# A change to a kernel

A Trainium2 kernel in raw Bass. Each change is traced through the code before it is run; then its result is given, and at the end why.

## The inputs

From the reference program:

~~~python
D_MODEL = 1024
BATCH = 1
SEQ = 1024
DEPTH = 2
DEC_BATCH = 8
DEC_SEQ = 4
PAST_LEN = 512
PAGE_SIZE = 128
N_MIXERS = 2
N_ATTN_LAYERS = (DEPTH + 1) // 2
N_CONV_LAYERS = DEPTH // 2
N_HEADS = 16
HEAD_DIM = D_MODEL // N_HEADS
N_KV_HEADS = 4
ROT_DIM = HEAD_DIM // 4
ROPE_THETA = 500000.0
IDX_HEADS = 8
IDX_DIM = 64
TOPK_MAX = 256
Q_BLOCK = 128
CONV_WIDTH = 3
D_FF = -(-8 * D_MODEL // (3 * 256)) * 256
EPS = 1e-6
Q_COLS = N_HEADS * HEAD_DIM
KV_COLS = N_KV_HEADS * HEAD_DIM
IQ_COLS = IDX_HEADS * IDX_DIM
ATTN_IN = Q_COLS + 2 * KV_COLS + IQ_COLS + IDX_DIM + IDX_HEADS
kernel_name = "dsa_shortconv_adaln_hybrid_step"
_drawn_inputs = setup_inputs
def setup_inputs(seed: int = 0) -> dict:
    key = jax.random.key(seed)
    ks = jax.random.split(key, 24)
    n_pages = PAST_LEN // PAGE_SIZE
    n_phys = (5 * DEC_BATCH * n_pages + 3) // 4
    def nrm(k, shape, scale=1.0):
        return scale * jax.random.normal(k, shape, jnp.float32)
    page_table = jax.random.permutation(ks[8], n_phys)[:DEC_BATCH * n_pages]
    page_table = page_table.reshape(DEC_BATCH, n_pages).astype(jnp.int32)
    return {
        "x_prompt": nrm(ks[0], (BATCH, SEQ, D_MODEL)),
        "x_sample": nrm(ks[1], (DEC_BATCH, DEC_SEQ, D_MODEL)),
        "c_prompt": nrm(ks[2], (BATCH, D_MODEL)),
        "c_sample": nrm(ks[3], (DEC_BATCH, D_MODEL)),
        "cache_k": nrm(ks[4], (N_ATTN_LAYERS, n_phys, PAGE_SIZE, N_KV_HEADS, HEAD_DIM)),
        "cache_v": nrm(ks[5], (N_ATTN_LAYERS, n_phys, PAGE_SIZE, N_KV_HEADS, HEAD_DIM)),
        "cache_kidx": nrm(ks[6], (N_ATTN_LAYERS, n_phys, PAGE_SIZE, IDX_DIM)),
        "state_conv": nrm(ks[7], (N_CONV_LAYERS, DEC_BATCH, CONV_WIDTH - 1, D_MODEL)),
        "page_table": page_table,
        "ada_w": nrm(ks[9], (DEPTH, D_MODEL, 6 * D_MODEL), 0.5 * D_MODEL ** -0.5),
        "ada_b": nrm(ks[10], (DEPTH, 6 * D_MODEL), 0.02),
        "norm1_g": 1.0 + nrm(ks[11], (DEPTH, D_MODEL), 0.02),
        "norm2_g": 1.0 + nrm(ks[12], (DEPTH, D_MODEL), 0.02),
        "final_g": 1.0 + nrm(ks[13], (D_MODEL,), 0.02),
        "attn_w_in": nrm(ks[14], (N_ATTN_LAYERS, D_MODEL, ATTN_IN), D_MODEL ** -0.5),
        "attn_w_out": nrm(ks[15], (N_ATTN_LAYERS, Q_COLS, D_MODEL), Q_COLS ** -0.5),
        "conv_w_in": nrm(ks[16], (N_CONV_LAYERS, D_MODEL, 3 * D_MODEL), D_MODEL ** -0.5),
        "conv_k": nrm(ks[17], (N_CONV_LAYERS, CONV_WIDTH, D_MODEL), CONV_WIDTH ** -0.5),
        "conv_w_out": nrm(ks[18], (N_CONV_LAYERS, D_MODEL, D_MODEL), D_MODEL ** -0.5),
        "ffn_w_gu": nrm(ks[19], (DEPTH, D_MODEL, 2 * D_FF), D_MODEL ** -0.5),
        "ffn_w_down": nrm(ks[20], (DEPTH, D_FF, D_MODEL), D_FF ** -0.5),
    }
def setup_inputs(seed=0):
    import zlib
    import numpy as np
    out = dict(_drawn_inputs(seed))
    spreads = {}
    factors = {'norm2_g': 6.551, 'final_g': 2.712, 'state_conv': 2.874}
    for name, (base, spread) in spreads.items():
        noise = np.random.default_rng([zlib.crc32(name.encode()), seed]).standard_normal(out[name].shape)
        drawn = base * np.exp(spread * noise) if base else spread * noise
        out[name] = __import__('jax').numpy.asarray(drawn.astype(out[name].dtype))
    for name, factor in factors.items():
        out[name] = (out[name] * factor).astype(out[name].dtype)
    return out
~~~

## The kernel

This version passes the check below. Parts that the changes do not touch are left out, as marked.

~~~python
import itertools
from collections import namedtuple
from contextlib import ExitStack
import concourse.bass as bass
from concourse import mybir
F32 = mybir.dt.float32
F32R = mybir.dt.float32r
BF16 = mybir.dt.bfloat16
I32 = mybir.dt.int32
ACT = mybir.ActivationFunctionType
ALU = mybir.AluOpType
AX_X = mybir.AxisListType.X
P = 128
D = 1024
KT = D // P
SEQ = 1024
NB = 8
DS = 4
NS = NB * DS
T = SEQ + NS
# ... lines 21 to 31 left out
EPS = 1e-6
SC = 64 ** -0.5
ISC = 64 ** -0.5 * 8 ** -0.5
NEG = -3e38
BIG = 1e30
WR = 4
# ... lines 38 to 53 left out
ORDER = (16, 8, 9, 10, 11, 12, 14, 15, 13, 0, 1, 2, 3, 4, 5, 6, 7)
# ... lines 55 to 78 left out
    at = [0.5 * x for i, b in enumerate(ends) for x in (2 * b - (7 if i in V_ITEMS else 10), 2 * b)]
# ... lines 80 to 83 left out
W_RING, A_RING, RING_FREE = {}, {}, {}
# ... lines 85 to 109 left out
H = T // 4
GS = 2 * H
LAST = SEQ - GS
ORD = (1, 2, 6, 5, 7, 3, 4)
T_AT = {4: 0, 5: 1, 6: 2, 1: 3, 7: 4, 2: 5, 3: 6}
LOADED = {1: 0, 2: 1, 6: 2, 5: 2, 7: 3, 3: 3, 4: 3}
QUARTER = ((0, 0), (0, 0), (0, 1), (1, 1), (1, 1), (0, 1), (1, 0))
WB = 1768
HALF = 7 * 2 * 4 * H
AREA = {"raw": WB, "ring": WB + 4096, "tA": WB + 8192, "sums": WB + 9248, "tB": WB + 10272, "t12": WB + 11328,
# ... lines 120 to 139 left out
ITEMS = []
PREP, RING, SLOT, DONE = [], [], {}, []
_res = 0
for _f, _name in enumerate(PHASES):
    for _stage, _kind, _at, _e, _groups in outline(_name):
        _n, _k = len(ITEMS), 7 if _stage in "UD" else 4
        ITEMS.append(Item(_n, _f, _stage, _kind, _at, _e, _groups, len(PREP), None if _stage == "Z" else len(RING), _res))
        for _pos in range(_k):
            if _stage != "Z":
# ... lines 149 to 154 stand in the diff
IN_PHASE = [[it for it in ITEMS if it.phase == f] for f in range(3)]
U_ITEMS = [[it for it in p if it.stage in "CU"] for p in IN_PHASE]
# ... lines 157 to 162 left out
PREP_AT = {}
for _it in ITEMS:
    if _it.stage in "CUD":
        for _pos in range(4 if _it.stage == "C" else 7):
# ... lines 167 to 179 left out
    it, pos = ITEMS[PREP[p][0]], PREP[p][1]
    if it.stage not in "CU":
# ... lines 182 to 196 left out
    if _it.stage in "UD":
# ... lines 198 to 208 left out
SET, TAKER, TAKEN, FREE = [], [], [], []
# ... lines 210 to 229 left out
        if _it.stage in "CU" and _it.kind in "gc":
# ... lines 231 to 234 left out
    if _it.stage in "CU" and _it.kind in "ub":
# ... lines 236 to 239 left out
    if _a.stage in "CU" and _a.kind in "ub":
# ... lines 241 to 243 left out
        elif 1 in _a.groups:
# ... lines 245 to 256 left out
def t_op(f, j):
# ... lines 258 to 270 stand in the diff
            ffn_w_gu, ffn_w_down, k_ident, k_rot, k_cos, k_sin, k_causal, k_causal_s, k_bitf, k_biti,
# ... lines 272 to 280 left out
    with ExitStack() as ctx:
        def sem(name):
            return ctx.enter_context(nc.semaphore(name))
        def sb(name, shape, dt=F32):
            return ctx.enter_context(nc.sbuf_tensor(name, shape, dt))
        pads = itertools.count()
        def place(at, *specs):
            with ExitStack() as inner:
                if at:
                    inner.enter_context(nc.sbuf_tensor(f"pad{next(pads)}", [P, at], F32))
                return [inner.enter_context(nc.sbuf_tensor(n, s, d)) for n, s, d in specs]
        def layout(*specs):
            return place(AREA["y"], *specs)
        ident, ones, vc, vec_g, sT, mod, gsc, wraw, uhi, ulo = place(
# ... lines 295 to 303 left out
        (hx,) = place(AREA["half1"], ("hx", [P, 2 * KT, T], F32))
        tsm = hx[:, 13, 0:NS].rearrange("p (b t) -> p b t", t=DS)
        (ring,) = place(AREA["ring"], ("ring", [P, 4, 2, 512], F32R))
        (tA, sums, tB, t12, zs) = place(AREA["tA"], ("tA", [P, 2, GS], F32), ("sums", [P, 2, 512], F32), ("tB", [P, 2, GS], F32),
                                        ("t12", [P, 2, H], F32), ("zs", [P, KT, NS], F32))
# ... lines 309 to 315 stand in the diff
                                        ("ya", [P, 2, 2, 2, GS], F32R), ("accs", [P, 2, GS], F32), ("xs2", [P, 2, GS], F32))
        (xf0,) = place(AREA["half0"], ("xf0", [P, 2, 28 * H], F32))
# ... lines 318 to 321 left out
        th = (th0, th1)
        xf = (xf0, xf1)
        tA4, tB4, rs4 = (t[:].rearrange("p a (b n) -> p (a b) n", b=2) for t in (tA, tB, rs2))
# ... lines 325 to 377 left out
        PS = ctx.enter_context(nc.psum_tensor("PS", [P, 8, 512], F32))
        bank = [PS[:, i, :] for i in range(8)]
        def wide(i):
            return PS[:, i:i + 2, :].rearrange("p b n -> p (b n)")
        vec_loaded, const_loaded = sem("vec_loaded"), sem("const_loaded")
        vec_mm, vec_rdy, c_rdy = sem("vec_mm"), sem("vec_rdy"), sem("c_rdy")
# ... lines 384 to 388 left out
        ada_mm, ada_read, gsc_rdy = sem("ada_mm"), sem("ada_read"), sem("gsc_rdy")
# ... lines 390 to 423 left out
        r_mm, rd_a, rd_d = sem("r_mm"), sem("rd_a"), sem("rd_d")
# ... lines 425 to 429 left out
        y_sp = [sem(f"y_sp{i}") for i in range(2)]
# ... lines 431 to 442 stand in the diff
        def chunk(n):
            return slice(CH * n, CH * (n + 1))
# ... lines 445 to 484 left out
        def part(layer, which, ft=None):
            m = 48 * layer + 8 * which
            return mod[:, m:m + 8, :] if ft is None else mod[:, m + ft, :]
        def sh_sc(q):
            return q // 2, 3 * (q % 2)
# ... lines 490 to 1102 left out
        def pool_norm0(pool):
            proj_lo(pool, 0)
            for n in range(NCH):
                for ft in F_POOL:
                    hi_done(pool, n, ft)
                    pool.tensor_tensor(hlo[:, ft, cols_of(n)], h_of(n, ft),
                                       hhi[:, ft, cols_of(n)].bitcast(F32), ALU.subtract).then_inc(f_lop, 1)
            pool.wait_ge(f_smp, 3)
            pool.tensor_tensor(hlo[:, :, SEQ:T], pas[:], hhi[:, :, SEQ:T].bitcast(F32), ALU.subtract).then_inc(f_smp, 1)
            for p in range(1, WR):
# ... lines 1113 to 1127 stand in the diff
        at = 0
        for i in TILES:
# ... lines 1130 to 1141 left out
        MX, SM, RI = 0, 8, 16
        BITF, BITI, WIR, HM, BS = 32, 64, 100, 104, 192
        NA = 2
# ... lines 1145 to 1306 left out
        def dve_select(dve, entries):
            E = len(entries)
# ... lines 1309 to 1736 left out
        def pe_out(pe):
# ... lines 1738 to 1753 left out
                        smp_values(pe, c - 2)
# ... lines 1755 to 1761 stand in the diff
                c = s // 2
# ... lines 1763 to 1772 left out
                if s in (2, 4, 7, 9):
                    i = (2, 4, 7, 9).index(s)
                    split_hi(act, "out", WR + i, MM0["out"] + 2 * i + 2)
# ... lines 1776 to 1784 stand in the diff
            act_row(act, 0, 0, 1)
# ... lines 1786 to 1802 left out
            act_square(act, 0, 1, 7)
# ... lines 1804 to 1810 stand in the diff
            pool_add(pool, 0, 1, 1)
# ... lines 1812 to 1818 left out
            pool_add(pool, 0, 1, 5)
# ... lines 1820 to 1826 stand in the diff
            gate = part(0, 2, m)
            dve.wait_ge(up_mm, MM0["out"] + k + 1)
            if k == 0:
                dve.wait_ge(y_back, 32)
            elif k == 8:
                dve.wait_ge(y_back2, 16)
            if n < 2:
                dve.scalar_tensor_tensor(out=y[:, m, chunk(n)], in0=b[:, 0:CH], scalar=gate[:, 0:1], in1=y[:, m, chunk(n)],
                                         op0=ALU.mult, op1=ALU.add).then_inc(yo_upd, 1)
                return
            dve.scalar_tensor_tensor(out=y[:, m, 2 * CH:SEQ], in0=b[:, 0:PC], scalar=gate[:, 0:1], in1=y[:, m, 2 * CH:SEQ],
                                     op0=ALU.mult, op1=ALU.add).then_inc(yo_tmp, 1)
            after(dve, yo_upd, k)
            dve.tensor_tensor(tsm[:], b[:, PC:CH].rearrange("p (b t) -> p b t", t=DS),
                              gate[:, 1:9].unsqueeze(2).to_broadcast([P, NB, DS]), ALU.mult).then_inc(yo_tmp, 1)
            dve.wait_ge(yo_tmp, 2 * (k - 16) + 2)
            dve.tensor_tensor(y[:, m, SEQ:T], y[:, m, SEQ:T], tsm[:].rearrange("p b t -> p (b t)"), ALU.add)\
                .then_inc(yo_upd, 1)
# ... lines 1845 to 1855 left out
        def dve_out_proj(dve):
            for s in range(N_SLOT):
# ... lines 1858 to 1868 left out
                elif 0 <= c - 2 < NB:
# ... lines 1870 to 1880 stand in the diff
                    dve_low_row(dve, 0, 0, ft)
# ... lines 1882 to 1888 left out
        RH, RL, TL, TH = 0, 1, 0, 1
# ... lines 1890 to 1893 left out
        def acc_of(f, s):
            return hx[:, 9, 0:GS] if f == 0 and s else acc_o[:, 0, :] if f == 0 else accs[:, s, :]
# ... lines 1896 to 1904 stand in the diff
        def row_shift(f, s, b):
            return 4 * H if b and f == 0 and s == 0 else 0
        def prompt_cols(f, s):
            return GS if s == 0 or f == 0 else LAST
# ... lines 1909 to 1925 left out
        def slot_of(p):
            n, pos = PREP[p]
            return zw[:, pos] if ITEMS[n].stage == "Z" else ring[:, (SLOT[p] + 1) % 4]
# ... lines 1929 to 2064 left out
        def pe_bank_free(pe, r):
            if FREE[r] is None:
                pe.wait_ge(yo_upd, 22 if SET[r] == 0 else 24)
            elif FREE[r][0] == "act":
                pe.wait_ge(rd_a, FREE[r][1])
            else:
                pe.wait_ge(rd_d, FREE[r][1])
        def pe_u_item(pe, it):
            summed = ITEMS[it.n - 1].stage == "C"
            for pos, i in enumerate(ORD):
# ... lines 2075 to 2077 left out
                for s in it.groups:
# ... lines 2079 to 2081 left out
                    for k in range(4):
                        hi, lo = w[:, RH, P * k:P * k + P], w[:, RL, P * k:P * k + P]
                        pe.matmul(out, hi, x[:, TH, k, :], start=(k == 0 and i in (1, 2, 5)), stop=False, skip_group_check=True)
                        pe.matmul(out, hi, x[:, TL, k, :], start=False, stop=False, skip_group_check=True)
                        last = pe.matmul(out, lo, x[:, TH, k, :], start=False, stop=(k == 3), skip_group_check=True)
                last.then_inc(r_mm, 1)
# ... lines 2088 to 2112 stand in the diff
                w = slot_of(it.prep + pos)
                pe_split_ready(pe, it.prep + pos)
                if it.e == 0:
                    pe.wait_ge(t_in[c % 2][LOADED[i]], T_IN0[c % 2][LOADED[i]] + 16 * (1, 1, 2, 3)[LOADED[i]] * load_count(it.phase, c))
                for q in range(2):
                    r = it.res + 2 * pos + q
                    pe_bank_free(pe, r)
                    for s in it.groups:
                        out, x = PS[:, 2 * SET[r] + s, 0:H], th[c % 2][:, :, T_AT[i]]
                        for k in range(2):
                            at = 256 * k + P * q
                            hi, lo = w[:, RH, at:at + P], w[:, RL, at:at + P]
                            pe.matmul(out, hi, x[:, TH, 2 * k + s, :], start=(k == 0 and i in (1, 2, 5)), stop=False,
                                      skip_group_check=True)
# ... lines 2127 to 2134 left out
        def pe_plain(pe, it, u):
# ... lines 2136 to 2145 left out
            for j, (at, n) in enumerate(plain_cols(s)):
                out = PS[:, 2 * SET[r] + j, 0:n]
                for b in range(2):
                    w = slot_of(it.prep + 2 * (m // 4) + b)
                    cols = slice(P * (m % 4), P * (m % 4) + P)
                    pe.matmul(out, w[:, RH, cols], x[:, TH, b, at:at + n], start=(b == 0), stop=False)
# ... lines 2152 to 2167 stand in the diff
            for it in D_ITEMS[f]:
                pe_d_item(pe, it)
            if f == 1:
                for u in range(16):
                    pe_plain(pe, IN_PHASE[f][-2], u)
# ... lines 2173 to 2179 stand in the diff
            n, pos = PREP[p]
            it = ITEMS[n]
            if it.stage in "UD" and pos in (2, 3, 4, 5):
                act.wait_ge(w_sum, S0 + SUM0[n] + (2, 1, 3, 4)[pos - 2])
            else:
                act.wait_ge(w_raw[(n + 1) % 2], raw_landed(n))
            if it.stage == "Z":
# ... lines 2187 to 2192 stand in the diff
        def act_piece(act, n, k):
            if (n, k) not in PIECE_AT:
# ... lines 2195 to 2198 left out
            act.wait_ge(rd_d, PAIR_END[ph, j, 1 if s is None else s])
# ... lines 2200 to 2215 left out
        def act_take(act, it, pos):
# ... lines 2217 to 2220 left out
            row = (4 if it.kind in "gc" else v_row(it.phase, it.at)) + b
# ... lines 2222 to 2252 left out
        def act_c_take(act, it, mi):
            if it.kind not in "gc":
                return
            r, s = it.res + mi, it.groups[0]
            act.wait_ge(r_mm, r + 1)
            if mi == 0:
# ... lines 2259 to 2281 stand in the diff
                act_split(act, PREP_AT[it.n, pos])
        def act_square(act, f, s, i):
            g = 2 * f + s
            w = prompt_cols(f, s)
            row = square_row(f, s, i)
            if f == 0 and s == 0:
                act.wait_ge(yo_upd, 16 if i == 7 else 13 + i - 4 if i > 3 else 8)
            elif f == 0:
                act.wait_ge(yo_upd, 17 + i)
# ... lines 2291 to 2326 stand in the diff
                act_square(act, f + 1, 0, u)
# ... lines 2328 to 2342 stand in the diff
                (act_c_item if it.stage == "C" else act_u_item)(act, it)
# ... lines 2344 to 2357 left out
        def pool_piece(pool, n, k):
# ... lines 2359 to 2363 left out
            lo, hi = stages[tp % 2][:, TL, :], stages[tp % 2][:, TH, :].bitcast(F32)
            if i is None:
                pool.tensor_tensor(lo, y[:, v + b, group(s)], hi, ALU.subtract).then_inc(t_lo, 1)
                return
            pool.tensor_tensor(lo.rearrange("p (s n) -> p s n", s=2), token_part(v, i), hi.rearrange("p (s n) -> p s n", s=2),
                               ALU.subtract).then_inc(t_lo, 1)
# ... lines 2370 to 2376 stand in the diff
            for pos in range(4 if it.stage == "C" else 7):
                pool_piece(pool, it.n, pos)
                pool_split(pool, PREP_AT[it.n, pos])
        def pool_z(pool, f):
            it, g = Z_ITEM[f], f + 1
# ... lines 2382 to 2395 stand in the diff
            for it in D_ITEMS[f]:
# ... lines 2397 to 2486 left out
        def dve_taps(dve, it, b):
            ft = 2 * it.at + b
            base = (1 + 2 * b) * T
            lo, hi = (0, SEQ) if len(it.groups) == 2 else ((0, GS), (GS, SEQ))[it.groups[0]]
# ... lines 2491 to 2528 left out
        def dve_c_take(dve, it, mi):
# ... lines 2530 to 2532 left out
            dve.wait_ge(rd_a, TAKEN[ITEMS[it.n - 1].res + mi])
            dve.wait_ge(r_mm, r + 1)
            row = 1 + 2 * mi if it.kind == "h" else v_row(it.phase, 0) + mi
            halves = lambda a: y[:, a, group(s)].rearrange("p (h n) -> p h n", h=2)
            dve.tensor_tensor(halves(row), PS[:, 2 * SET[r]:2 * SET[r] + 2, 0:H], halves(4 + mi), ALU.mult).then_inc(rd_d, 1)
        def dve_row(dve, f, s, ft):
# ... lines 2539 to 2613 stand in the diff
                p = PREP_AT[it.n, pos]
# ... lines 2615 to 2653 left out
        def dve_plain(dve, it, u):
            m, s = (u // 2, u % 2) if it.stage == "P" else (u % 8, u // 8)
            r = it.res + u
            dve.wait_ge(r_mm, r + 1)
            after(dve, rd_d, TAKEN[r] - 2)
            w = H if s == 0 else LAST // 2
            b = 2 * SET[r]
            out = y[:, m, GS * s:GS * s + 2 * w].rearrange("p (j n) -> p j n", j=2)
            ins = dve.scalar_tensor_tensor(out=out, in0=PS[:, b:b + 2, 0:w], scalar=gate_of(it.phase, m)[:, 0:1], in1=out,
                                           op0=ALU.mult, op1=ALU.add)
            if s:
                ins = dve.tensor_tensor(zs[:, m, :], zs[:, m, :], PS[:, b + 1, w:w + NS], ALU.add)
            ins.then_inc(rd_d, 1)
        def dve_fix(dve, f):
            z4 = zs[:].rearrange("p k (b t) -> p k b t", t=DS)
            dve.wait_ge(rd_d, TAKEN[Z_ITEM[f - 1].res + 15])
            dve.tensor_tensor(z4, z4, gate_of(f - 1)[:, :, 1:9].unsqueeze(3).to_broadcast([P, KT, NB, DS]), ALU.mult).then_inc(y_fix, 1)
            dve.wait_ge(y_rs, (16, 48, 64)[f - 1])
            dve.wait_ge(y_fix, S0 + 2 * f - 1)
            dve.tensor_tensor(y[:, :, SEQ:T], y[:, :, SEQ:T], zs[:], ALU.add).then_inc(y_fix, 1)
        def dve_reduce(dve, f):
            dve.wait_ge(n_sq, SQ0[2 * f + 1] + 9)
# ... lines 2676 to 2692 stand in the diff
            dve.wait_ge(n_sm, S0 + 4 * f + 2)
            dve.tensor_tensor(v4, v4, part(lay, pt)[:, :, 1:9].unsqueeze(3).to_broadcast([P, KT, NB, DS]), ALU.add).then_inc(n_sm, 1)
            dve.wait_ge(n_sm, S0 + 4 * f + 3)
        def dve_z(dve, f, late):
# ... lines 2697 to 2699 left out
            for u in range(8):
# ... lines 2701 to 2705 left out
                if late is not None:
# ... lines 2707 to 2728 stand in the diff
        def dve_phase(dve, f):
# ... lines 2730 to 2732 left out
            dve.memset(zs[:], 0.0).then_inc(n_sm, 1)
            dve.wait_ge(n_sm, S0 + 4 * f + 4)
# ... lines 2735 to 2745 left out
        def pe_end_conv(pe):
            pe.wait_ge(rd_d, TAKEN[D_END[2] - 1])
            for kt in range(KT):
                last = pe.transpose(bank[6 + kt // 4][0:18, (kt % 4) * P:(kt % 4) * P + P], uc[:, kt, :], ident[:])
# ... lines 2750 to 2756 stand in the diff
            else:
# ... lines 2758 to 2950 left out
def _constants():
    import numpy as np
    pos = np.concatenate([np.arange(SEQ), np.tile(PAST + np.arange(DS), NB)]).astype(np.float32)
# ... lines 2954 to 2956 left out
    C, S, R = np.ones((P, T), np.float32), np.zeros((P, T), np.float32), np.zeros((P, P), np.float32)
# ... lines 2958 to 2967 left out
    row = np.arange(P)
# ... lines 2969 to 3004 left out
~~~

## The check

Each version is built for the chip and then run in the instruction-level simulator with its race detector on. The run must end, and the outputs must be finite and agree with the reference within bounds. A version can fail by a data race, a semaphore race, a deadlock, NaN or inf, wrong values, a read of memory that it has not written, or a refusal by the build. The simulator fills memory that was never written with NaN and refuses most reads of bytes that still belong to an earlier tile.

## Change 1, to the kernel above

~~~diff
--- before.py
+++ after.py
@@ -149,6 +149,8 @@
                 SLOT[len(PREP)] = len(RING)
                 RING.append(len(PREP))
                 DONE.append(_res + {"U": _pos + 1, "C": _pos // 2 + 1, "D": 2 * _pos + 2, "P": 8 + 8 * (_pos // 2)}[_stage])
+                if _stage == "C" and _pos % 2 == 0:
+                    DONE[-1] = None
             PREP.append((_n, _pos))
         _res += {"U": 7, "C": 2, "D": 14}.get(_stage, 16)
 N_RES = _res
@@ -258,13 +260,16 @@
     done = [(g, k) for g in range(3) for k in range(2 * N_CHUNKS[PHASES[g]])]
     return 4 * done.index((f, j))
 SQ0 = [0, 8, 16, 24, 33, 41, 50, 58]
+AD0 = [0, 6, 12, 18, 24, 30, 36, 43]
+NBLK, BLK = 6, GS // 6
+C_ITEMS = [it.n for it in ITEMS if it.stage == "C"]
 T_ORD = (6, 5, 4, 7)
 def row_lo(f, s, ft):
-    return 24 * f + 8 * s + ft + 1
+    return 24 * f + 11 * s + ft + 1
 def sum_lo(f, s, i):
-    return 24 * f + 16 + 4 * s + T_ORD.index(i) + 1
-def sum_op(f, s):
-    return 8 * f + 4 * s
+    return 24 * f + (8 + T_ORD.index(i) if s == 0 and i != 7 else 19 if s == 0 else 20 + T_ORD.index(i)) + 1
+def sum_op(f, s, i):
+    return 8 * f + (5, 6, 4, 7, 15, 16, 14, 17).index(i + (10 if s else 0)) + 1
 C_END = {(it.phase, it.groups[0]): it.res + 2 for it in ITEMS if it.stage == "C"}
 def program(nc, x_prompt, x_sample, c_prompt, c_sample, cache_k, cache_v, cache_kidx, state_conv, page_table,
             ada_w, ada_b, norm1_g, norm2_g, final_g, attn_w_in, attn_w_out, conv_w_in, conv_k, conv_w_out,
@@ -309,7 +314,7 @@
         (us,) = place(AREA["t12"], ("us", [P, 2, NB, 6], F32))
         (stage0,) = place(AREA["tB"], ("stage0", [P, 2, GS], F32R))
         (stage1,) = place(AREA["gap"], ("stage1", [P, 2, GS], F32R))
-        (rs2,) = place(AREA["gap"], ("rs2", [P, 2, GS], F32))
+        (rs2, st6) = place(AREA["gap"], ("rs2", [P, 2, GS], F32), ("st6", [P, 4, 8], F32))
         (th0,) = place(AREA["half0"], ("th0", [P, 2, 7, 4, H], F32R))
         (th1,) = place(AREA["half1"], ("th1", [P, 2, 7, 4, H], F32R))
         (za, zw, ya, accs, xs2) = place(AREA["half1"], ("za", [P, 2, 2, 2, GS], F32R), ("zw", [P, 4, 2, 512], F32R),
@@ -431,12 +436,13 @@
         y_rl = [sem(f"y_rl{i}") for i in range(2)]
         y_rs = sem("y_rs")
         n_sq, n_ad, n_ms, n_rt, n_rs = (sem(f"n_{x}") for x in ("sq", "ad", "ms", "rt", "rs"))
-        n_x, n_af, n_t, n_hi, n_lop = (sem(f"n_{x}") for x in ("x", "af", "t", "hi", "lop"))
+        n_x, n_t, n_hi, n_lop = (sem(f"n_{x}") for x in ("x", "t", "hi", "lop"))
         S0 = NB
         co_mm, fin_mm, n_sum = ss_mm, st_mm, sv_mm
         fin_eva, co_ev, diag_rdy, fin_ev = ss_exp, kst_rdy, ss_min, so_inv
         cv, y_fix, t_op_done, w_sum, n_sm = sp_rdy, so_lo, ksa_rdy, so_hi, st_ev
-        n_rd = sem("n_rd")
+        n_rd, n_bc = sem("n_rd"), sem("n_bc")
+        c_mm = c_rdy
         def after(eng, s, v):
             if not isinstance(v, int) or v > 0:
                 eng.wait_ge(s, v)
@@ -1113,15 +1119,27 @@
                 proj_lo(pool, p)
         G0, G1 = 2, 2 + N_SG
         M_W = ADA0 + 8 * SG_W
+        def dve_sample_shift(dve, q):
+            lay, pt = sh_sc(q)
+            sh = part(lay, pt)
+            return dve.tensor_tensor(sh[:, :, 1:9], sh[:, :, 1:9], sh[:, :, 0:1].to_broadcast([P, KT, 8]), ALU.subtract)
         def dve_gains(dve):
             dve_bias(dve, ADA0, M_W, G0 + SG_W, 2)
+            dve_sample_shift(dve, 1)
             dve_gsc(dve, 1)
             dve.wait_ge(gsc_rdy, 2)
         def dve_gains_late(dve):
             dve_bias(dve, M_W, ADA0 + ADA1, G1, 3)
             for q in range(2, 4):
+                dve_sample_shift(dve, q)
                 dve_gsc(dve, q)
             dve.wait_ge(gsc_rdy, 4)
+            for f in range(3):
+                lay, pt = sh_sc(f + 1)
+                sh = part(lay, pt)
+                last = dve.tensor_tensor(vec_g[:, 4 * f:4 * f + 4].unsqueeze(2), sh[:, 4:8, 0:1], sh[:, 0:4, 0:1], ALU.subtract)
+            last.then_inc(gsc_rdy, 1)
+            dve.wait_ge(gsc_rdy, 5)
         TILES = list(range(2, 8))
         L_OF = {i: P * (i + 1) for i in range(8)}
         S_AT = {}
@@ -1755,7 +1773,9 @@
             for k in range(16, 24):
                 pe_out_item(pe, k)
                 if k == 16:
-                    pe_sum(pe, 0, 0)
+                    pe_stats(pe, 0, 0)
+                if k == 17:
+                    pe_broadcast(pe, 0, 0)
         SQUARES_AT = {15: (0, 1), 16: (2, 3), 17: (4,), 18: (5,), 19: (6,)}
         def act_out_proj(act):
             for s in range(N_SLOT):
@@ -1776,9 +1796,10 @@
                 for i in SQUARES_AT.get(s, ()):
                     act_square(act, 0, 0, i)
             act_square(act, 0, 0, 7)
+            act_root_ahead(act)
             split_hi(act, "out", KT, MM0["out"] + 17)
+            act_root(act, 0, 0)
             act_square(act, 0, 1, 0)
-            act_root(act, 0, 0)
             split_hi(act, "out", KT + 1, MM0["out"] + 18)
             act_square(act, 0, 1, 1)
             act_row(act, 0, 0, 0)
@@ -1804,7 +1825,7 @@
         def pool_out(pool):
             for m in range(WR, KT):
                 split_lo(pool, "out", m)
-            for i in range(1, KT):
+            for i in range(1, KT - 1):
                 pool_add(pool, 0, 0, i)
             split_lo(pool, "out", KT)
             split_lo(pool, "out", KT + 1)
@@ -1820,7 +1841,6 @@
             pool_split(pool, 2)
             pool_add(pool, 0, 1, 6)
             pool_split(pool, 3)
-            pool_add(pool, 0, 1, 7)
         def dve_out_item(dve, k):
             j, n = out_item(k)
             m, b = OM[j], out_bank(k)
@@ -1870,11 +1890,10 @@
                     dve_smp_lo(dve, c - 2)
             dve_out_item(dve, 16)
             dve_mean(dve, 0, 0)
-            dve_recip(dve, 0, 0, 0)
-            dve_recip(dve, 0, 0, 1)
+            dve_recip(dve, 0, 0)
+            dve_out_item(dve, 17)
             dve_row(dve, 0, 0, 0)
             dve_row(dve, 0, 0, 1)
-            dve_out_item(dve, 17)
             for k in range(18, 21):
                 for ft in (2 * k - 36, 2 * k - 35):
                     dve_row(dve, 0, 0, ft + 2)
@@ -1896,9 +1915,17 @@
         def square_of(f, s, i):
             if i == 0:
                 return acc_of(f, s)
+            if f in (1, 2) and s == 0 and i == KT - 1:
+                return tA[:, 0, :]
             return hx[:, 10 + i % 2, 0:GS] if f == 0 and s else acc_o[:, 1 + i % 2, :] if f == 0 else xs2[:, i % 2, :]
-        def rstd_of(f, s):
-            return hx[:, 12, 0:GS] if f == 0 and s == 0 else rs2[:, s, :]
+        def stat_of(f, s):
+            return hx[0:BLK, 12, GS:GS + NBLK] if f == 0 and s == 0 else st6[0:BLK, s, 0:NBLK]
+        def diag_of(f, s):
+            return hx[0:BLK, 12, 0:GS] if f == 0 and s == 0 else rs2[0:BLK, s, :]
+        def rstd_of(s):
+            return wide(4 + 2 * s)[:, 0:GS]
+        def means_at(s, w=BLK):
+            return PS[0:w, 5 + 2 * s, 400:400 + NBLK]
         def norm_row(f, s, k, b):
             at = GS * k + row_shift(f, s, b)
             return xf[s][:, (TH, TL)[b], at:at + GS]
@@ -2088,25 +2115,38 @@
         def pe_c_item(pe, it):
             f, s = it.phase, it.groups[0]
             fresh = it.kind in "gc"
-            for mi in range(2):
-                r = it.res + mi
-                pe_bank_free(pe, r)
-                for b in range(2):
-                    p = it.prep + 2 * mi + b
-                    w = slot_of(p)
+            for mi, ft in side_by_side() if fresh else by_halves():
+                b, k = divmod(ft, 4)
+                r, p = it.res + mi, it.prep + 2 * mi + b
+                w = slot_of(p)
+                if ft == 0:
+                    pe_bank_free(pe, r)
+                if k == 0:
                     pe_split_ready(pe, p)
-                    for k in range(4):
-                        if fresh and mi == 0:
-                            pe.wait_ge(n_lop, row_lo(f, s, 4 * b + k))
-                        hi, lo = w[:, RH, P * k:P * k + P], w[:, RL, P * k:P * k + P]
-                        for h in range(2):
-                            out, x = PS[:, 2 * SET[r] + h, 0:H], th[s][:, :, (T_AT[1], T_AT[2])[b] + h]
-                            pe.matmul(out, hi, x[:, TH, k, :], start=(b == 0 and k == 0), stop=False, skip_group_check=True)
-                            pe.matmul(out, hi, x[:, TL, k, :], start=False, stop=False, skip_group_check=True)
-                            last = pe.matmul(out, lo, x[:, TH, k, :], start=False, stop=(b == 1 and k == 3), skip_group_check=True)
-                last.then_inc(r_mm, 1)
-                if fresh and s == 0 and mi == 0:
-                    pe_sum(pe, f, 1)
+                if fresh and mi == 0:
+                    pe.wait_ge(n_lop, row_lo(f, s, ft))
+                hi, lo = w[:, RH, P * k:P * k + P], w[:, RL, P * k:P * k + P]
+                for h in range(2):
+                    out, x = PS[:, 2 * SET[r] + h, 0:H], th[s][:, :, (T_AT[1], T_AT[2])[b] + h]
+                    pe.matmul(out, hi, x[:, TH, k, :], start=(ft == 0), stop=False, skip_group_check=True)
+                    pe.matmul(out, hi, x[:, TL, k, :], start=False, stop=False, skip_group_check=True)
+                    last = pe.matmul(out, lo, x[:, TH, k, :], start=False, stop=(ft == 7), skip_group_check=True)
+                if ft == 7:
+                    last.then_inc(r_mm, 1)
+                elif (mi, ft) == (1, 3):
+                    last.then_inc(c_mm, 1)
+                if not fresh and s == 0 and (mi, ft) == (0, 3):
+                    pe_broadcast(pe, f, 1)
+            if fresh and s == 0:
+                pe_stats(pe, f, 1)
+        def by_halves():
+            return [(mi, 4 * b + k) for b in range(2) for mi in range(2) for k in range(4)]
+        def side_by_side():
+            for ft in range(KT + 2):
+                if ft < KT:
+                    yield 0, ft
+                if ft >= 2:
+                    yield 1, ft - 2
         def pe_d_item(pe, it):
             c = it.at
             for pos, i in enumerate(ORD):
@@ -2152,16 +2192,26 @@
                     pe.matmul(out, w[:, RH, cols], x[:, TL, b, at:at + n], start=False, stop=False)
                     last = pe.matmul(out, w[:, RL, cols], x[:, TH, b, at:at + n], start=False, stop=(b == 1))
             last.then_inc(r_mm, 1)
-        def pe_sum(pe, f, s):
+        def pe_stats(pe, f, s):
             g = 2 * f + s
-            pe.wait_ge(n_ad, 7 * g + 7)
+            pe.wait_ge(n_ad, AD0[g] + 6)
+            pe.wait_ge(n_sq, SQ0[g] + 8)
             if f and s:
                 pe.wait_ge(n_rd, f)
             after(pe, n_ms, g)
-            acc = acc_of(f, s)
-            for h in range(2):
-                last = pe.matmul(PS[:, 4 + h, 0:H], ones[:], acc[:, H * h:H * h + H], start=True, stop=True)
+            acc, tail = acc_of(f, s), square_of(f, s, KT - 1)
+            for j in range(NBLK):
+                w = min(BLK, prompt_cols(f, s) - BLK * j)
+                pe.matmul(means_at(s)[:, j:j + 1], acc[:, BLK * j:BLK * j + BLK], ones[:, 0:1], start=True, stop=False,
+                          skip_group_check=True)
+                last = pe.matmul(means_at(s, w)[:, j:j + 1], tail[:, BLK * j:BLK * j + w], ones[:, 0:1], start=False, stop=True,
+                                 skip_group_check=True)
             last.then_inc(n_sum, 1)
+        def pe_broadcast(pe, f, s):
+            pe.wait_ge(n_rs, 2 * (2 * f + s) + 2)
+            for c in (slice(0, 512), slice(512, GS)):
+                last = pe.matmul(rstd_of(s)[:, c], ones[0:BLK, :], diag_of(f, s)[:, c], start=True, stop=True)
+            last.then_inc(n_bc, 1)
         def pe_phase(pe, f):
             for it in U_ITEMS[f]:
                 (pe_c_item if it.stage == "C" else pe_u_item)(pe, it)
@@ -2173,7 +2223,9 @@
             for u in range(16):
                 pe_plain(pe, Z_ITEM[f], u)
                 if f < 2 and u == 9:
-                    pe_sum(pe, f + 1, 0)
+                    pe_stats(pe, f + 1, 0)
+                if f < 2 and u == 10:
+                    pe_broadcast(pe, f + 1, 0)
                 if f == 2:
                     pe_end_step(pe, u)
         def act_split(act, p):
@@ -2187,6 +2239,8 @@
                 act.wait_ge(r_mm, D_ITEMS[it.phase][7].res + 14 if it.phase != 1 else U_END[1])
             elif SLOT[p] < 4:
                 act.wait_ge(up_mm, MM0["out"] + 21 + SLOT[p])
+            elif DONE[SLOT[p] - 4] is None:
+                act.wait_ge(c_mm, C_ITEMS.index(PREP[RING[SLOT[p] - 4]][0]) + 2)
             else:
                 act.wait_ge(r_mm, DONE[SLOT[p] - 4])
             act.activation(slot_of(p)[:, RH, :], split_source(p), ACT.Copy).then_inc(w_hi, 1)
@@ -2259,23 +2313,31 @@
                 act.wait_ge(y_sp[s], 16 * (it.phase + 1))
             out = y[:, 4 + mi, group(s)].rearrange("p (h n) -> p h n", h=2)
             act.activation(out, PS[:, 2 * SET[r]:2 * SET[r] + 2, 0:H], ACT.Silu if it.kind == "g" else ACT.Copy).then_inc(rd_a, 1)
-        def act_c_build(act, f, step):
-            if step == 1:
-                act_root(act, f, 1)
-            if step in (2, 3):
-                for ft in range(4 * step - 8, 4 * step - 4):
-                    act_row(act, f, 1, ft)
-            if step > 3:
-                s = step // 2 - 2
-                for i in ((6, 5), (4, 7) if s == 0 else (4,))[step % 2]:
-                    act_high_sum(act, f, s, i)
         def act_c_item(act, it):
-            step = 2 * (it.kind in "uh") + 4 * it.groups[0]
-            for mi in range(2):
-                act_c_build(act, it.phase, step + mi)
-                act_c_take(act, it, mi)
-                for pos in (2 * mi, 2 * mi + 1):
-                    act_split(act, PREP_AT[it.n, pos])
+            f, split = it.phase, lambda pos: act_split(act, PREP_AT[it.n, pos])
+            if it.kind in "gc":
+                if it.groups[0]:
+                    for ft in range(4, KT):
+                        act_row(act, f, 1, ft)
+                split(0)
+                if it.groups[0]:
+                    act_high_sum(act, f, 0, 7)
+                act_c_take(act, it, 0)
+                split(1)
+                act_c_take(act, it, 1)
+                act_high_sum(act, f, it.groups[0], 6)
+                if it.groups[0] == 0:
+                    act_root(act, f, 1)
+                act_high_sum(act, f, it.groups[0], 5)
+                split(2)
+                split(3)
+                return
+            act_high_sum(act, f, it.groups[0], 4)
+            for pos in range(4):
+                split(pos)
+                if it.groups[0] == 0 and pos in (1, 2):
+                    act_row(act, f, 1, 2 * pos - 2)
+                    act_row(act, f, 1, 2 * pos - 1)
         def act_d_item(act, it):
             for pos in range(7):
                 act_piece(act, it.n, pos)
@@ -2291,36 +2353,45 @@
             else:
                 act.wait_ge(rd_d, TAKEN[Z_ITEM[f - 1].res + 8 * s + i])
             if i:
-                after(act, n_ad, 7 * g + (i - 2 if i > 1 else 0))
+                after(act, n_ad, AD0[g] + (i - 2 if i > 1 else 0))
             act.activation(square_of(f, s, i)[:, 0:w], y[:, row, GS * s:GS * s + w], ACT.Square).then_inc(n_sq, 1)
         def act_square_samples(act, f):
             act.wait_ge(y_fix, S0 + 2 * f)
             act.activation(zs[:], y[:, :, SEQ:T], ACT.Square).then_inc(n_sq, 1)
         def act_root(act, f, s):
             act.wait_ge(n_ms, 2 * f + s + 1)
-            act.activation(rstd_of(f, s), rstd_of(f, s), ACT.Sqrt).then_inc(n_rt, 1)
+            act.activation(stat_of(f, s), stat_of(f, s), ACT.Sqrt).then_inc(n_rt, 1)
+        def act_root_ahead(act):
+            act.activation(st6[:, 3, 0:1], ones[:, 0:1], ACT.Sqrt)
         def act_row(act, f, s, ft):
-            n, w = 8 * (2 * f + s) + ft + 1, prompt_cols(1, s)
             k, b = ft % 4, ft // 4
+            act.wait_ge(n_x, 8 * (2 * f + s) + ft + 1)
+            at = (T_AT[1], T_AT[2])[b]
+            act.activation(th[s][:, TH, at:at + 2, k, :], norm_row(f, s, k, b).rearrange("p (h n) -> p h n", h=2), ACT.Identity,
+                           bias=shift_of(f, ft)).then_inc(n_hi, 1)
+        def shift_of(f, ft):
             lay, pt = sh_sc(f + 1)
-            row = norm_row(f, s, k, b)
-            act.wait_ge(n_x, n)
-            act.activation(row[:, 0:w], row[:, 0:w], ACT.Identity, bias=part(lay, pt, ft)[:, 0:1], scale=gsc[:, f + 1, ft, 0:1])\
-                .then_inc(n_af, 1)
-            act.wait_ge(n_af, n)
-            at = (T_AT[1], T_AT[2])[b]
-            act.activation(th[s][:, TH, at:at + 2, k, :], row.rearrange("p (h n) -> p h n", h=2), ACT.Copy).then_inc(n_hi, 1)
+            return part(lay, pt, ft)[:, 0:1]
+        def sum_shift(f, i, k):
+            return shift_of(f, 4 + k) if i == 6 else vec_g[:, 4 * f + k:4 * f + k + 1]
         def sum_of(f, s, i):
             if f == 0 and s == 0 and i == 4:
                 return xf1[:, TL, 8 * H:12 * H].rearrange("p (k n) -> p k n", k=4)
             return {5: tA4, 6: tB4, 4: tB4, 7: rs4}[i]
         def act_high_sum(act, f, s, i):
-            act.wait_ge(n_t, sum_op(f, s) + {6: 2, 5: 3, 4: 4, 7: 3}[i])
+            act.wait_ge(n_t, sum_op(f, s, i))
             if i == 7:
                 act.wait_ge(r_mm, C_END[f, s])
-            act.activation(th[s][:, TH, T_AT[i]], sum_of(f, s, i), ACT.Copy).then_inc(n_hi, 1)
+            if i in (4, 5):
+                act.activation(th[s][:, TH, T_AT[i]], sum_of(f, s, i), ACT.Copy).then_inc(n_hi, 1)
+                return
+            for k in range(4):
+                last = act.activation(th[s][:, TH, T_AT[i], k, :], sum_of(f, s, i)[:, k, :], ACT.Identity, bias=sum_shift(f, i, k))
+            last.then_inc(n_hi, 1)
         def act_z(act, f):
             it = Z_ITEM[f]
+            if f < 2:
+                act_root_ahead(act)
             for u in range(8):
                 if (it.n, u) in PREP_AT:
                     act_split(act, PREP_AT[it.n, u])
@@ -2328,15 +2399,14 @@
             if f == 2:
                 return
             g = f + 1
-            for i in range(3):
-                act_square(act, g, 1, i)
+            act_square(act, g, 1, 0)
             act_root(act, g, 0)
-            for i in (3, 4, 5):
-                act_square(act, g, 1, i)
+            act_square(act, g, 1, 1)
+            act_square(act, g, 1, 2)
             for ft in range(8):
                 act_row(act, g, 0, ft)
-                if ft in (3, 5):
-                    act_square(act, g, 1, 6 if ft == 3 else 7)
+                if 1 <= ft <= 5:
+                    act_square(act, g, 1, ft + 2)
             act_square_samples(act, g)
         def act_phase(act, f):
             for it in U_ITEMS[f]:
@@ -2370,7 +2440,7 @@
         def pool_add(pool, f, s, i):
             g, w = 2 * f + s, prompt_cols(f, s)
             pool.wait_ge(n_sq, SQ0[g] + i + 1)
-            after(pool, n_ad, 7 * g + i - 1)
+            after(pool, n_ad, AD0[g] + i - 1)
             acc = acc_of(f, s)[:, 0:w]
             pool.tensor_tensor(acc, acc, square_of(f, s, i)[:, 0:w], ALU.add).then_inc(n_ad, 1)
         def pool_u_item(pool, it):
@@ -2382,14 +2452,12 @@
             for u in range(8):
                 if (it.n, u) in PREP_AT:
                     pool_split(pool, PREP_AT[it.n, u])
-                if u:
+                if u and (u < 7 or f == 2):
                     pool_add(pool, g, 0, u)
             if f == 2:
                 return
-            for i in range(1, 6):
+            for i in range(1, 7):
                 pool_add(pool, g, 1, i)
-            pool_add(pool, g, 1, 6)
-            pool_add(pool, g, 1, 7)
         def pool_phase(pool, f):
             for it in U_ITEMS[f]:
                 pool_u_item(pool, it)
@@ -2539,75 +2607,89 @@
             w = prompt_cols(1, s)
             v = norm_row(f, s, ft % 4, ft // 4)
             if ft == 0:
-                dve.wait_ge(n_rs, 2 * (2 * f + s) + 2)
+                dve.wait_ge(n_bc, 2 * f + s + 1)
             if s:
                 dve.tensor_copy(v[:, w:GS], zs[:, ft, :])
-            dve.tensor_tensor(v[:, 0:w], y[:, ft, GS * s:GS * s + w], rstd_of(f, s)[:, 0:w], ALU.mult).then_inc(n_x, 1)
+            dve.scalar_tensor_tensor(out=v[:, 0:w], in0=y[:, ft, GS * s:GS * s + w], scalar=gsc[:, f + 1, ft, 0:1],
+                                     in1=rstd_of(s)[:, 0:w], op0=ALU.mult, op1=ALU.mult).then_inc(n_x, 1)
         def dve_low_row(dve, f, s, ft):
             k, at = ft % 4, (T_AT[1], T_AT[2])[ft // 4]
             dve.wait_ge(n_hi, row_lo(f, s, ft))
-            dve.tensor_tensor(th[s][:, TL, at:at + 2, k, :], norm_row(f, s, k, ft // 4).rearrange("p (h n) -> p h n", h=2),
-                              th[s][:, TH, at:at + 2, k, :].bitcast(F32), ALU.subtract).then_inc(n_lop, 1)
+            dve.scalar_tensor_tensor(out=th[s][:, TL, at:at + 2, k, :],
+                                     in0=norm_row(f, s, k, ft // 4).rearrange("p (h n) -> p h n", h=2), scalar=shift_of(f, ft),
+                                     in1=th[s][:, TH, at:at + 2, k, :].bitcast(F32), op0=ALU.add, op1=ALU.subtract).then_inc(n_lop, 1)
         def dve_sum_ops(dve, f, s, i):
-            g, c = 2 * f + s, sum_op(f, s)
+            g = 2 * f + s
             def x(b, h):
                 at = row_shift(f, s, b)
                 return xf[s][:, (TH, TL)[b], at:at + 4 * GS].rearrange("p (k h n) -> p k h n", k=4, h=2)[:, :, h, :]
             if i == 5:
-                dve.wait_ge(n_af, 8 * g + 8)
+                dve.wait_ge(n_x, 8 * g + 8)
+                if s:
+                    dve.wait_ge(n_lop, sum_lo(f, 0, 4))
+                elif f:
+                    dve.wait_ge(n_sum, S0 + g + 1)
+                dve.tensor_tensor(tA4, x(0, 1), x(0, 0), ALU.subtract).then_inc(n_t, 1)
+            elif i == 6:
+                dve.wait_ge(n_t, sum_op(f, s, 5))
+                dve.tensor_tensor(tB4, x(1, 1), tA4, ALU.subtract).then_inc(n_t, 1)
+            elif i == 7:
+                dve.wait_ge(n_bc, 2 * f + 2)
                 if s:
                     dve.wait_ge(n_lop, sum_lo(f, 0, 7))
-                dve.tensor_tensor(tA4, x(0, 1), x(0, 0), ALU.subtract).then_inc(n_t, 1)
-            elif i == 6:
-                dve.wait_ge(n_t, c + 1)
-                dve.tensor_tensor(tB4, x(1, 1), tA4, ALU.subtract).then_inc(n_t, 1)
-            elif i == 7:
-                dve.wait_ge(n_x, 16 * f + 16)
                 dve.tensor_tensor(rs4, x(1, 1), x(0, 1), ALU.subtract).then_inc(n_t, 1)
             else:
-                if f or s:
-                    dve.wait_ge(n_lop, sum_lo(f, s, 6))
-                else:
-                    dve.wait_ge(n_t, c + 3)
+                dve.wait_ge(n_lop, sum_lo(f, s, 6))
                 dve.tensor_tensor(sum_of(f, s, 4), x(1, 0), tB4, ALU.subtract).then_inc(n_t, 1)
         def dve_low_sum(dve, f, s, i):
             dve.wait_ge(n_hi, sum_lo(f, s, i))
-            if i == 5 or i == 6 and f == 0 and s == 0:
-                dve.wait_ge(n_t, sum_op(f, s) + 4)
-            dve.tensor_tensor(th[s][:, TL, T_AT[i]], sum_of(f, s, i), th[s][:, TH, T_AT[i]].bitcast(F32), ALU.subtract).then_inc(n_lop, 1)
+            dve.wait_ge(n_t, sum_op(f, s, i))
+            hi = th[s][:, TH, T_AT[i]].bitcast(F32)
+            if i in (4, 5):
+                dve.tensor_tensor(th[s][:, TL, T_AT[i]], sum_of(f, s, i), hi, ALU.subtract).then_inc(n_lop, 1)
+                return
+            for k in range(4):
+                last = dve.scalar_tensor_tensor(out=th[s][:, TL, T_AT[i], k, :], in0=sum_of(f, s, i)[:, k, :], scalar=sum_shift(f, i, k),
+                                                in1=hi[:, k, :], op0=ALU.add, op1=ALU.subtract)
+            last.then_inc(n_lop, 1)
         def dve_c_build(dve, f, step):
+            row, low = lambda ft: dve_row(dve, f, 1, ft), lambda ft: dve_low_row(dve, f, 1, ft)
+            if step == 0:
+                dve_sum_ops(dve, f, 0, 5)
+                dve_sum_ops(dve, f, 0, 6)
             if step == 1:
                 dve_mean(dve, f, 1)
-                dve_recip(dve, f, 1, 0)
-                dve_recip(dve, f, 1, 1)
+                dve_low_sum(dve, f, 0, 6)
+                dve_recip(dve, f, 1)
+                dve_sum_ops(dve, f, 0, 4)
+            if step == 2:
+                dve_low_sum(dve, f, 0, 5)
+                dve_low_sum(dve, f, 0, 4)
                 dve_samples(dve, f)
-                dve_row(dve, f, 1, 0)
-                dve_row(dve, f, 1, 1)
-            if step == 2:
-                for ft in range(4):
-                    dve_low_row(dve, f, 1, ft)
-                    dve_row(dve, f, 1, ft + 2)
+                row(0)
+                row(1)
+                low(0)
+                row(2)
             if step == 3:
-                for ft in range(4, 8):
-                    dve_low_row(dve, f, 1, ft)
+                low(1)
+                row(3)
+            if step == 4:
+                for ft in range(2, KT):
+                    low(ft)
                     if ft < 6:
-                        dve_row(dve, f, 1, ft + 2)
-            if step > 3 and step % 2 == 0:
-                s = step // 2 - 2
-                dve_sum_ops(dve, f, s, 5)
-                dve_sum_ops(dve, f, s, 6)
-                dve_sum_ops(dve, f, s, 7)
-                if f or s:
-                    dve_low_sum(dve, f, s, 6)
-            if step > 3 and step % 2:
-                s = step // 2 - 2
-                dve_sum_ops(dve, f, s, 4)
-                if f == 0 and s == 0:
-                    dve_low_sum(dve, f, s, 6)
-                dve_low_sum(dve, f, s, 5)
-                dve_low_sum(dve, f, s, 4)
-                if s == 0:
-                    dve_low_sum(dve, f, s, 7)
+                        row(ft + 2)
+            if step == 5:
+                dve_sum_ops(dve, f, 0, 7)
+                dve_sum_ops(dve, f, 1, 5)
+                dve_low_sum(dve, f, 0, 7)
+                dve_sum_ops(dve, f, 1, 6)
+                dve_low_sum(dve, f, 1, 6)
+            if step == 6:
+                dve_sum_ops(dve, f, 1, 4)
+                dve_low_sum(dve, f, 1, 5)
+            if step == 7:
+                dve_low_sum(dve, f, 1, 4)
+                dve_sum_ops(dve, f, 1, 7)
         def dve_c_item(dve, it, late):
             step = 2 * (it.kind in "uh") + 4 * it.groups[0]
             for pos in range(4):
@@ -2676,17 +2758,20 @@
             dve.tensor_reduce(acc_of(f, 1)[:, LAST:GS], zs[:].rearrange("p k t -> p t k"), AX_X, ALU.add).then_inc(n_rd, 1)
         def dve_mean(dve, f, s):
             dve.wait_ge(n_sum, S0 + 2 * f + s + 1)
-            dve.tensor_scalar(rstd_of(f, s).rearrange("p (h n) -> p h n", h=2), PS[:, 4:6, 0:H], 1.0 / D, EPS, ALU.mult, ALU.add)\
-                .then_inc(n_ms, 1)
-        def dve_recip(dve, f, s, h):
-            dve.wait_ge(n_rt, 2 * f + s + 1)
-            v = rstd_of(f, s)[:, H * h:H * h + H]
+            dve.tensor_scalar(stat_of(f, s), means_at(s), 1.0 / D, EPS, ALU.mult, ALU.add).then_inc(n_ms, 1)
+        def dve_recip(dve, f, s):
+            g, v = 2 * f + s, stat_of(f, s)
+            dve.wait_ge(n_rt, g + 1)
             dve.reciprocal(v, v).then_inc(n_rs, 1)
+            dve.wait_ge(n_rs, 2 * g + 1)
+            dve.tensor_tensor(diag_of(f, s).rearrange("p (j t) -> p j t", j=NBLK),
+                              ident[0:BLK, 0:BLK].unsqueeze(1).to_broadcast([BLK, NBLK, BLK]),
+                              v.unsqueeze(2).to_broadcast([BLK, NBLK, BLK]), ALU.mult).then_inc(n_rs, 1)
         def dve_samples(dve, f):
             v4 = zs[:].rearrange("p k (b t) -> p k b t", t=DS)
             lay, pt = sh_sc(f + 1)
-            dve.wait_ge(n_rs, 4 * f + 4)
-            dve.tensor_tensor(zs[:], y[:, :, SEQ:T], rstd_of(f, 1)[:, LAST:GS].unsqueeze(1).to_broadcast([P, KT, NS]), ALU.mult)\
+            dve.wait_ge(n_bc, 2 * f + 2)
+            dve.tensor_tensor(zs[:], y[:, :, SEQ:T], rstd_of(1)[:, LAST:GS].unsqueeze(1).to_broadcast([P, KT, NS]), ALU.mult)\
                 .then_inc(n_sm, 1)
             dve.wait_ge(n_sm, S0 + 4 * f + 1)
             dve.tensor_tensor(v4, v4, gsc[:, f + 1, :, 1:9].unsqueeze(3).to_broadcast([P, KT, NB, DS]), ALU.mult).then_inc(n_sm, 1)
@@ -2707,22 +2792,20 @@
                     dve_sums(dve, late + 1)
             if f == 2:
                 return
-            for u in range(8, 11):
-                dve_plain(dve, it, u)
+            dve_plain(dve, it, 8)
+            dve_plain(dve, it, 9)
             dve_mean(dve, g, 0)
-            dve_plain(dve, it, 11)
-            dve_recip(dve, g, 0, 0)
-            dve_plain(dve, it, 12)
-            dve_recip(dve, g, 0, 1)
+            dve_recip(dve, g, 0)
+            dve_plain(dve, it, 10)
             dve_row(dve, g, 0, 0)
             dve_row(dve, g, 0, 1)
-            dve_plain(dve, it, 13)
+            dve_plain(dve, it, 11)
             for ft in range(8):
                 if ft < 6:
                     dve_row(dve, g, 0, ft + 2)
-                if ft in (1, 3):
-                    dve_plain(dve, it, 14 if ft == 1 else 15)
                 dve_low_row(dve, g, 0, ft)
+                if ft < 4:
+                    dve_plain(dve, it, 12 + ft)
                 if ft == 4:
                     dve_fix(dve, g)
             dve_reduce(dve, g)
@@ -2750,7 +2833,7 @@
             last.then_inc(co_mm, 1)
         def pe_end_sum(pe, s):
             g = 6 + s
-            pe.wait_ge(n_ad, 7 * g + 7)
+            pe.wait_ge(n_ad, AD0[g] + 7)
             if s:
                 pe.wait_ge(n_rd, 3)
                 pe.wait_ge(rd_d, TAKEN[Z_END.res + 15])
~~~

### Trace

1. Hunks in order.
 - DONE gets None for even positions of C items.
 - Tables: AD0, NBLK, BLK and C_ITEMS are new; row_lo, sum_lo and sum_op are renumbered.
 - st6 is placed after rs2; n_af goes; n_bc is new; c_mm is c_rdy reused.
 - dve_sample_shift is new, and vec_g columns 0 to 11 become shift differences.
 - Out projection: pe_stats and pe_broadcast replace pe_sum, and the add of i=7 goes.
 - stat_of, diag_of and means_at are new, and rstd_of moves to banks 4-7; tA holds some tail squares.
 - pe_c_item interleaves its two results.
 - act_split may wait on c_mm; act_c_item, act_row and act_high_sum are rewritten; act_z is reordered, and pool_z drops its adds of i=7 for f below 2.
 - dve_row, dve_low_row, dve_sum_ops, dve_low_sum and dve_c_build are rewritten.
 - dve_mean, dve_recip and dve_samples follow; dve_z is reordered; pe_end_sum uses AD0.

2. Counts for n_ad. Pool now adds i=1..6 for g=0 to 5, which is 6 each, giving bases 0,6,12,18,24,30,36. At f=2 `if u and (u < 7 or f == 2)` gives 7 adds, so AD0[7]=43. pe_stats waits for `AD0[g] + 6` and `SQ0[g] + 8`. For g=2 that is n_ad 18 and n_sq 24: six adds and the tail square. The counts agree.

3. Does the tail square get overwritten before the PE reads it? For f=1, s=0 it sits in `tA[:, 0, :]`. The s=1 squares use xs2. The next tA writer is sum 5, which waits `n_sum, S0 + g + 1`, the PE's own increment. This closes.

4. Statistics. GS=528, BLK=88, NBLK=6. For s=0 the six columns land in PS[0:88,5,400:406], for s=1 in bank 7. For s=1 the last tail block has w=min(88,496-440)=56. The sample part of acc comes from dve_reduce, awaited through n_rd when f and s are nonzero.
 stat_of has BLK=88 partitions, `diag_of` is 88 by 528, and the broadcast matmul `ones[0:BLK,:]` times the block diagonal gives 528 columns in two banks, 512 and 16. Shapes agree. Bank assignments of SET are in lines left out, so nothing is claimed about them.

5. The algebra of the shift. x rows are now unshifted. Sum 5 is x(0,1)-x(0,0), where the shift cancels; sum 6 carries the b=1 shift; sum 4 cancels; sum 7 carries b=1 minus b=0. sum_shift gives `shift_of(f, 4 + k)` for 6 and vec_g for 7. Sample columns get their own shift minus column 0, then the common bias. This is consistent.

6. Order numbers. n_t per phase: s=0 is 5→1, 6→2, 4→3, 7→4; s=1 is 5→5, 6→6, 4→7, 7→8. dve_c_build issues s=0 sums 5,6 (step 0), 4 (step 1), 7 (step 5). s=1 sums are 5,6 (step 5), 4 (step 6), 7 (step 7). At step 5 the calls run 7 of s=0, then 5 of s=1: 4, 5. n_hi: rows 1-8, 6/5/4 at 9-11, s=1 rows at 12-19, sum 7 at 20. ACT issues them in that order. No cycle shows.

7. Which bytes do the sums read, and who has written them by then? `xf0` is placed at AREA["half0"] as [P,2,28*H]; `th0` is placed at the same address as [P,2,7,4,H]. So word n of xf0's half is word n of th0's half, and token position j of th0 covers 4H*j to 4H*j+4H, with H=264.
 norm_row puts row k of b=0 at GS*k=2H*k in half TH. The four rows fill 0..8H, positions 0 and 1. For b=1 the half is TL, at 0..8H, or 4H..12H when f=0 and s=0 through row_shift.

8. Question: do rows survive until sum 7 of s=0? It reads `x(1, 1), x(0, 1)`, every k. ACT in the s=0 "gc" item calls `act_high_sum(act, f, it.groups[0], 5)`, which waits for n_t 8f+1 only and writes `th[s][:, TH, T_AT[5]]`, position 1, words 4H..8H. Those are rows k=2,3 of b=0.
 In the following item, high sum 4 writes position 0, rows k=0,1 of b=0. DVE step 2 does `dve_low_sum(dve, f, 0, 5)` and `(…, 4)`, writing TL positions 1 and 0. For f=1 these are exactly the b=1 rows.
 Sum 7 is issued at step 5, in the s=1 item, with only `n_bc, 2 * f + 2` to wait for. By then DVE has passed the n_hi waits for sums 5 and 4, so all b=0 rows hold rounded high parts of the sums on every schedule. rs4 thus becomes a difference of other data.
 In the removed order, sum 7 came third and high sum 5 waited for number 3; that protection has gone.

9. Can another copy supply the rows? `x(b, h)` still slices xf[s], and no line between step 2 and step 5 rewrites xf0: dve_row of s=0 ended in dve_z or the out projection, and the rows made at steps 2 to 4 are for s=1, in xf[1]. No line restores them.

10. A second place, f=0 and s=0. Step 1 runs `dve_low_sum(dve, f, 0, 6)` before `dve_sum_ops(dve, f, 0, 4)`, and sum 4 even waits for `sum_lo(f, s, 6)`. Low sum 6 writes TL position 2, words 8H..12H. With the shift of 4H, x(1,0) for k=2,3 lies in 8H..12H. Sum 4 therefore reads low parts of sum 6 there. The old code put low sum 6 after sum 4 for exactly f=0, s=0. This is a second deterministic corruption.

11. Would a race or NaN be met first? The overwrites are ordered: ACT's write of sum 5 increments n_hi, DVE's low sum waits for it, and sum 7 follows on DVE. Sum 4 and low sum 6 are on one engine with a wait on n_lop between them. The bytes are written and finite, so neither the race detector nor the NaN fill has cause to object. rs2 is clear of the diagonal because n_bc precedes sum 7.

12. Other reused storage. The f=0, s=0 sum 4 goes to xf1[TL, 8H:12H], words 2112..3168 of half1, which is hx row 2 and clear of rows 9 to 12. DVE writes st6's statistics before they are read; ACT's root_ahead only touches column 0 of index 3.

13. Weighing. Step 8 is certain in every phase: operand 7, one of seven products' token operands, is built from overwritten rows. Step 10 adds operand 4 in phase 0. Both feed the U products and hence the outputs, with errors of the size of the activations. Unseen bank assignments leave some room for a race or PSUM conflict, but the printed lines point to finite wrong values.

Verdict before the run: it gives wrong values (chance of passing: 6 in 100).

### Result

The version read memory that it had not written, or went out of bounds.

~~~text
RuntimeError: Attempt to read data for sbuf tensor xf0 (id: 52) accessed memory that's potentially conflicting with
  - th0 (line 296, 
~~~

## Trying a fix

Steps 10 and 8 found it. The message's `xf0` read over `th0` is likely sum 4's, later sum 7's; it is cut after line 296. Sum 7 must precede highs 5 and 4 and overlapping lows, including low 6 at f=0, s=0. The s=1 sum 7 repeats the slip.

~~~diff
--- before.py
+++ after.py
@@ -2329,8 +2329,8 @@
                 if it.groups[0] == 0:
                     act_root(act, f, 1)
-                act_high_sum(act, f, it.groups[0], 5)
                 split(2)
                 split(3)
                 return
+            act_high_sum(act, f, it.groups[0], 5)
             act_high_sum(act, f, it.groups[0], 4)
             for pos in range(4):
@@ -2380,5 +2380,5 @@
             return {5: tA4, 6: tB4, 4: tB4, 7: rs4}[i]
         def act_high_sum(act, f, s, i):
-            act.wait_ge(n_t, sum_op(f, s, i))
+            act.wait_ge(n_t, sum_op(f, s, 7 if i == 5 else i))
             if i == 7:
                 act.wait_ge(r_mm, C_END[f, s])
@@ -2640,9 +2640,12 @@
                 dve.tensor_tensor(rs4, x(1, 1), x(0, 1), ALU.subtract).then_inc(n_t, 1)
             else:
-                dve.wait_ge(n_lop, sum_lo(f, s, 6))
+                if f or s:
+                    dve.wait_ge(n_lop, sum_lo(f, s, 6))
+                else:
+                    dve.wait_ge(n_t, sum_op(f, s, 6))
                 dve.tensor_tensor(sum_of(f, s, 4), x(1, 0), tB4, ALU.subtract).then_inc(n_t, 1)
         def dve_low_sum(dve, f, s, i):
             dve.wait_ge(n_hi, sum_lo(f, s, i))
-            dve.wait_ge(n_t, sum_op(f, s, i))
+            dve.wait_ge(n_t, sum_op(f, s, 7 if f == 0 and s == 0 and i == 6 else i))
             hi = th[s][:, TH, T_AT[i]].bitcast(F32)
             if i in (4, 5):
@@ -2660,8 +2663,12 @@
             if step == 1:
                 dve_mean(dve, f, 1)
-                dve_low_sum(dve, f, 0, 6)
+                if f:
+                    dve_low_sum(dve, f, 0, 6)
                 dve_recip(dve, f, 1)
                 dve_sum_ops(dve, f, 0, 4)
             if step == 2:
+                dve_sum_ops(dve, f, 0, 7)
+                if f == 0:
+                    dve_low_sum(dve, f, 0, 6)
                 dve_low_sum(dve, f, 0, 5)
                 dve_low_sum(dve, f, 0, 4)
@@ -2680,5 +2687,4 @@
                         row(ft + 2)
             if step == 5:
-                dve_sum_ops(dve, f, 0, 7)
                 dve_sum_ops(dve, f, 1, 5)
                 dve_low_sum(dve, f, 0, 7)
@@ -2687,8 +2693,8 @@
             if step == 6:
                 dve_sum_ops(dve, f, 1, 4)
+                dve_sum_ops(dve, f, 1, 7)
                 dve_low_sum(dve, f, 1, 5)
             if step == 7:
                 dve_low_sum(dve, f, 1, 4)
-                dve_sum_ops(dve, f, 1, 7)
         def dve_c_item(dve, it, late):
             step = 2 * (it.kind in "uh") + 4 * it.groups[0]
~~~

Each sum now reads its rows before any high or low part reaches them, and the order 5, 6, 4, 7 keeps every `n_t`, `n_hi` and `n_lop` number. The new wait chain is ACT's high 5 on sum 7, on `n_bc`, on the second C item's first matmuls, whose weights were likely split an item earlier. A deadlock through the left-out part of `dve_c_item`, or another fault hidden by the first, remains the main risk. Chance of passing: 62 in 100.

The patched version passed the check.

The pass bears out that the order of sums 4 and 7 against the high and low parts was the fault, and the patch cures it (not run on a chip). The wait on `n_bc` is real, since sum 7 fills `rs2`, where the s=1 diagonal lies. High sum 5 now stands in the second item of each pair, so its early place there is given up. The forecast's "likely split an item earlier" rested on left-out lines. No hunk was tested alone.

## Why change 1 failed

The deciding rule is the check's own: most reads are refused when their bytes belong to another tile. Before the change, sum 7 was issued third and high sum 5 waited for number 3. For f=0, s=0, low sum 6 also waited for number 4, which was sum 4. A chip would be harmed too: by the code's arithmetic the sums would take overwritten operands, giving wrong values (not run).

The trace in hindsight. Steps 8 and 10 found both overwrites. Step 11 went wrong: "The bytes are written and finite, so neither the race detector nor the NaN fill has cause to object." That tested two checks and skipped a third, printed in The check: the simulator "refuses most reads of bytes that still belong to an earlier tile". Step 7 had already set the two tensors on the same bytes under two names.

Step 13 repeated that error in its conclusion, "finite wrong values". Sum 4 of phase 0 is issued at `dve_c_build` step 1, ahead of sum 7 at step 5, so by the printed order its read should be the first one refused; the cut message does not name it. Step 8 left out s=1, where sum 7 at step 7 follows low sums 5 and 4.

Step 4 gave the last tail block of s=1 as w=56 without a condition. That holds for f above 0: `prompt_cols` returns GS for f=0, so there w is 88. This slip has no part in the failure.

The patched version has neither the sum 4 nor the sum 7 fault.

To carry over. When a change reorders reads and writes of two tensors placed on the same bytes, compute each read's range against every earlier write under the other name. Most stale reads there are an ownership refusal in this simulator before they are a wrong value.
